# A change to a kernel

A Trainium2 kernel in Tile. Each change is traced through the code before it is run; then its result is given, and at the end why.

## The inputs

From the reference program:

~~~python
D_MODEL = 1024
BATCH = 1
SEQ = 256
DEPTH = 1
MIX_WIDTH = D_MODEL
RWKV_WIDTH = MIX_WIDTH // 2
POOL_WIDTH = MIX_WIDTH - RWKV_WIDTH
HEAD_SIZE = 64
N_HEADS = RWKV_WIDTH // HEAD_SIZE
D_DECAY_LORA = max(32, int(round(1.8 * RWKV_WIDTH ** 0.5 / 32)) * 32)
D_AAA_LORA = max(32, int(round(1.8 * RWKV_WIDTH ** 0.5 / 32)) * 32)
D_GATE_LORA = max(32, int(round(0.6 * RWKV_WIDTH ** 0.8 / 32)) * 32)
POOL_WINDOWS = (2, 4, 8, 16)
N_POOL_GROUPS = len(POOL_WINDOWS)
POOL_GROUP = POOL_WIDTH // N_POOL_GROUPS
D_FF = 256 * ((8 * D_MODEL // 3 + 255) // 256)
SPLIT_SIZES = (RWKV_WIDTH, RWKV_WIDTH, RWKV_WIDTH, D_DECAY_LORA, D_AAA_LORA, D_GATE_LORA, POOL_WIDTH)
RWKV_COLS = sum(SPLIT_SIZES[:6])
IN_COLS = sum(SPLIT_SIZES)
RMS_EPS = 1e-6
GN_EPS = 64e-5
L2_EPS = 1e-12
MIX_WIDTH_2 = D_MODEL
HEAD_DIM = 64
SWA_Q_HEADS = 8
SWA_KV_HEADS = 2
SWA_GROUP = SWA_Q_HEADS // SWA_KV_HEADS
WINDOW = 128
BLOCK = 128
DIFF_HEADS = 4
DIFF_VDIM = 2 * HEAD_DIM
Q_BLOCK = 128
def setup_inputs(seed=0):
    out = dict(first_inputs(seed))
    for name, value in second_inputs(seed + 1).items():
        if name != "x":
            out[name + "_2"] = value
    return out
def setup_inputs(seed=0):
    import zlib
    import numpy as np
    out = dict(_drawn_inputs(seed))
    spreads = {}
    factors = {'w_lora_up': 5.965,
     'a0': 3.165,
     'ln_b': 2.758,
     'g_mix_2': 3.094,
     'sinks_2': 8.0,
     'g_diff_2': 5.406,
     'g_cross_2': 8.0,
     'g_mem_2': 8.0,
     'g_mlp_2': 9.703,
     'g_final_2': 7.953}
    for name, (base, spread) in spreads.items():
        noise = np.random.default_rng([zlib.crc32(name.encode()), seed]).standard_normal(out[name].shape)
        drawn = base * np.exp(spread * noise) if base else spread * noise
        out[name] = __import__('jax').numpy.asarray(drawn.astype(out[name].dtype))
    for name, factor in factors.items():
        out[name] = (out[name] * factor).astype(out[name].dtype)
    return out
~~~

## The kernel

This version passes the check below. Parts that the changes do not touch are left out, as marked.

~~~python
import math
from contextlib import ExitStack
import concourse.bass as bass
import concourse.tile as tile
from concourse import mybir
from concourse._compat import with_exitstack
F32 = mybir.dt.float32
F32R = mybir.dt.float32r
BF16 = mybir.dt.bfloat16
I32 = mybir.dt.int32
AF = mybir.ActivationFunctionType
ALU = mybir.AluOpType
AX = mybir.AxisListType
PSUM = bass.MemoryType.PSUM
DRAM = bass.MemoryType.DRAM
P = 128
S = 256
D = 1024
KC = D // P
FF = 2816
FC = FF // P
FF2 = 4096
FC2 = FF2 // P
NPAIR = 4
CH = 64
NCH = S // CH
KAPPA = math.exp(-0.5)
LAM_INIT = 0.8 - 0.6 * math.exp(-0.3 * 0)
# ... lines 29 to 35 stand in the diff
_o = 0
for _n in _VEC1024:
    PC[_n] = _o
    _o += 8
for _n in _VEC512:
    PC[_n] = _o
    _o += 4
for _n in ("mu_r", "mu_k", "mu_v"):
    PC[_n] = _o
    _o += 4
for _n, _w in (("mu_wa", 1), ("mu_g", 1), ("g_diff_2", 1), ("lams", 4), ("sinks", 8)):
    PC[_n] = _o
    _o += _w
NPC = _o
# ... lines 50 to 60 left out
NCR = _o
QC = {"wl": (0, 512), "al": (512, 1024), "gl": (1024, 1536)}
NQ = 1536
# ... lines 64 to 71 left out
T_FFN_UP = tiles_of([(0, 8)], [(128 * i, 128 * i + 128) for i in range(FC)])
T_FFN_UP1 = [(0, 4, 0, 128), (4, 4, 0, 128)] + T_FFN_UP[1:]
T_FFN_DN = tiles_of([(0, 8), (8, 8), (16, 6)], [(128 * i, 128 * i + 128) for i in range(8)])
T_WIN = tiles_of([(0, 8)], W_IN_COLS)
T_OUT = [(k0, 4, c, c + 256) for k0 in (4, 0) for c in range(0, 1024, 256)]
T_OUT2 = [(k0, 4, c, c + 256) for k0 in (0, 4) for c in range(0, 1024, 256)]
# ... lines 78 to 83 left out
)
T_CQ = tiles_of([(0, 8)], [(128 * i, 128 * i + 128) for i in range(8)])
T_CKV = tiles_of([(0, 4), (4, 4)], [(1024 + 256 * i, 1280 + 256 * i) for i in range(4)]) + tiles_of(
    [(0, 8)], [(128 * i, 128 * i + 128) for i in range(8)]
)
T_UP = tiles_of([(0, 8)], [(128 * i, 128 * i + 128) for i in range(FC2)])
T_DN = tiles_of([(8 * k, 8) for k in range(4)], [(128 * i, 128 * i + 128) for i in range(8)])
class Stream:
    def __init__(self, nc, pools, ap, tiles):
        self.nc, self.pools, self.ap, self.tiles = nc, pools, ap, list(tiles)
        self.at, self.off, self.ready = 0, 0, []
    def load(self):
        nc = self.nc
        raw_pool, hi_pool, lo_pool = self.pools
        k0, nk, c0, c1 = self.tiles[self.at]
        self.at += 1
        w = c1 - c0
        n = nk * w
        raw = raw_pool.tile([P, WT], F32, tag="raw", name="raw")
        nc.sync.dma_start(raw[:, :n], self.ap[self.off : self.off + P * n].rearrange("(p n) -> p n", p=P))
        self.off += P * n
        hi = hi_pool.tile([P, WT], F32R, tag="hi", name="hi")
        lo = lo_pool.tile([P, WT], F32R, tag="lo", name="lo")
        nc.scalar.copy(hi[:, :n], raw[:, :n])
        nc.vector.tensor_tensor(lo[:, :n], raw[:, :n], hi[:, :n].bitcast(F32), op=ALU.subtract)
        view = lambda t: t[:, :n].rearrange("p (k c) -> p k c", k=nk)
        self.ready.append((k0, nk, view(hi), view(lo)))
    def next(self):
        if not self.ready:
            self.load()
        return self.ready.pop(0)
@with_exitstack
def tile_kernel(ctx: ExitStack, tc: tile.TileContext, a, out: bass.AP, dump=None):
    nc = tc.nc
    ctx.enter_context(tc.manual_schedule(engines={mybir.EngineType.PE}))
    V, A, G, PE = nc.vector, nc.scalar, nc.gpsimd, nc.tensor
    cons = ctx.enter_context(tc.tile_pool(name="cons", bufs=1))
    act = ctx.enter_context(tc.tile_pool(name="act", bufs=3))
    tmp = ctx.enter_context(tc.tile_pool(name="tmp", bufs=2))
    wraw = ctx.enter_context(tc.tile_pool(name="wraw", bufs=3))
    whi = ctx.enter_context(tc.tile_pool(name="whi", bufs=4))
    wlo = ctx.enter_context(tc.tile_pool(name="wlo", bufs=4))
    ps_mm = ctx.enter_context(tc.tile_pool(name="ps_mm", bufs=4, space=PSUM))
    ps_sm = ctx.enter_context(tc.tile_pool(name="ps_sm", bufs=4, space=PSUM))
    dram = ctx.enter_context(tc.tile_pool(name="dram", bufs=1, space=DRAM))
    wpools = (wraw, whi, wlo)
    def bank(pool=None, name="bank"):
        pool = pool or ps_sm
        return pool.tile([P, 512], F32, tag="b", name=name)
    def mmbank():
        return bank(ps_mm, "mmb")
    par = cons.tile([P, NPC], F32, name="par")
# ... lines 136 to 138 left out
    def pv(name, j=0, w=1):
        return par[:, PC[name] + j : PC[name] + j + w]
# ... lines 141 to 153 left out
    def lookup(name, *args, **kw):
        if table["set"] != name:
            load = A.preload_act_table_set(name).ins
            for u in table["users"]:
                tc.add_manual_dep(load, u.name, NOSYNC, reason="table set")
            table.update(set=name, load=load, users=[])
        ins = A.activation(*args, **kw).ins
        tc.add_manual_dep(ins, table["load"].name, NOSYNC, reason="table set")
        table["users"].append(ins)
        return ins
    SIGTANH = "sigmoid_and_others"
# ... lines 165 to 169 left out
        lookup(LNEXP, l, mean, AF.Ln, bias=EPS[eps])
        lookup(LNEXP, y, l, AF.Exp, scale=-0.5)
# ... lines 172 to 174 left out
        V.scalar_tensor_tensor(t, mean, float(eps), y, op0=ALU.add, op1=ALU.mult)
        V.tensor_tensor(t, t, y, op=ALU.mult)
# ... lines 177 to 179 left out
    def split(dst, j, src, scale=None, lo=None):
        eng = lo or V
        hi, lo = dst[:, j, 0, :], dst[:, j, 1, :]
# ... lines 183 to 190 left out
    class SumSq:
# ... lines 192 to 195 left out
        def add(self, src, scale=None):
            split = self.split and self.at == KC - 1
            dst = self.acc
            if split:
                dst = self.last = tmp.tile([P, S], F32, tag="ss_last", name="ss_last")
            elif self.at:
                dst = tmp.tile([P, S], F32, tag="ss_sq", name="ss_sq")
# ... lines 203 to 206 left out
            else:
                t = tmp.tile([P, S], F32, tag="ss_t", name="ss_t", bufs=1)
                G.tensor_scalar(t, src, scale, None, op0=ALU.mult)
                G.tensor_tensor(dst, t, t, op=ALU.mult)
            if self.at and not split:
                self.tail = G.tensor_tensor(self.acc, self.acc, dst, op=ALU.add).ins
            self.at += 1
        def g_mean_into(self, dst, ones, first, last):
            PE.matmul(dst, lhsT=ones, rhs=self.acc, start=first, stop=last and self.last is None, skip_group_check=True)
            yield
            if self.last is not None:
                PE.matmul(dst, lhsT=ones, rhs=self.last, start=False, stop=last, skip_group_check=True)
        def mean_into(self, *args):
            for _ in self.g_mean_into(*args):
                pass
        def mean(self):
            b = bank()
            self.mean_into(b[:, :S], cgv("ones"), True, True)
            return b[:, :S]
    def mm3(dst, hi, lo, x, k, first, last):
        xh, xl = x[:, k, 0, :], x[:, k, 1, :]
# ... lines 228 to 233 stand in the diff
            k0, nk, hi, lo = st.next()
            for k in range(nk):
                mm3(dst, hi[:, k, :m], lo[:, k, :m], x, k0 + k, k0 + k == 0, k0 + k == KC - 1)
                yield
            done = k0 + nk
    def proj_tile(st, x, dst, m=P):
        for _ in g_proj(st, x, dst, m):
            pass
    class Filler:
        def __init__(self, *gens):
            self.gens = list(gens)
        def __call__(self, n):
            while n > 0 and self.gens:
                try:
                    next(self.gens[0])
                    n -= 1
                except StopIteration:
                    self.gens.pop(0)
        def drain(self):
# ... lines 253 to 259 stand in the diff
            s.add(xj, g)
    HS = CH * CH + CH
    NU = NPAIR * NCH
    def rows(d, h):
        return d[:, h, 0 : CH * CH].rearrange("u (s t) -> s u t", t=CH)
    def blocks(d):
        fl = d.rearrange("u h n -> (u h n)")
        return bass.AP(fl.tensor, fl.offset, [[HS // 4, P], [CH, 16], [1, 16]])
    def units(tl):
        return tl.rearrange("p a (c t) -> p (a c) t", t=CH)
    dZs = [dram.tile([NU, 2, HS], F32, name=f"dZ{i}") for i in range(2)]
    def zero_blocks(pool):
        zt = pool.tile([64, CH], F32, name="zt", bufs=1)
        behind(G.memset(zt, 0.0).ins, marks["pool"])
        for dZ in dZs:
            for h in range(2):
                G.dma_start(rows(dZ, h), zt[:, None, :].to_broadcast((64, NU, CH)))
    xa = new_act("xa")
    ss = SumSq()
    sg1 = Stream(nc, wpools, a["g1"], T_FFN_UP1)
    su1 = Stream(nc, wpools, a["u1"], T_FFN_UP)
    for j in range(KC):
        if j % 2 == 0:
            nc.sync.dma_start(xT[:, j : j + 2, :], a["x"][:, j : j + 2, :])
        split(xa, j, xT[:, j, :], pv("ffn1_norm", j))
        ss.add(xT[:, j, :])
        if j in (1, 3):
            sg1.load()
    su1.load()
    nc.sync.dma_start(cg, a["cg"])
    marks = {}
    def behind(ins, mark):
        tc.add_manual_dep(ins, mark.name, NOSYNC, reason="order")
    def swiglu(x, norm, sg, su, n_dn, xnew, gain, ss, mid=None, late=1, early=None):
        sd = Stream(nc, wpools, a[n_dn], T_FFN_DN)
        with tc.tile_pool(name="h", bufs=1) as hp, tc.tile_pool(name="ht", bufs=2) as ht:
# ... lines 296 to 318 stand in the diff
                    gated(f, bg, bu)
                    if early:
                        next(early, None)
# ... lines 322 to 333 stand in the diff
        b = bank()
        for t in range(2):
            PE.matmul(b[:, t : t + 1], lhsT=rs[0:1, t * P : (t + 1) * P], rhs=one1, start=True, stop=True)
        r = tmp.tile([P, 2], F32, tag=name, name=name, bufs=1)
        V.tensor_copy(r, b[:, :2])
        return r
    def g_proj_n(st, x, banks, ntile):
        for i in range(ntile):
            k0, nk, hi, lo = st.next()
            for t in range(2):
                dst = banks[t]
                for k in range(nk):
                    xh, xl = (x[:, k0 + k, s, t * P : (t + 1) * P] for s in (0, 1))
                    f, l = k0 + k == 0, k0 + k == KC - 1
                    PE.matmul(dst, lhsT=xh, rhs=hi[:, k, :], start=f, stop=False, skip_group_check=True)
                    PE.matmul(dst, lhsT=xl, rhs=hi[:, k, :], start=False, stop=False, skip_group_check=True)
                    PE.matmul(dst, lhsT=xh, rhs=lo[:, k, :], start=False, stop=l, skip_group_check=True)
                    yield
    def proj_n(st, x, banks, ntile):
        for _ in g_proj_n(st, x, banks, ntile):
# ... lines 354 to 356 left out
    def memory_operand():
        nonlocal mg
        mg = new_act("mg")
        with tc.tile_pool(name="memp", bufs=2) as mp:
# ... lines 361 to 369 left out
    def g_memory_values(st, rmN, Vm):
        for j in range(4):
            bs = [mmbank(), mmbank()]
# ... lines 373 to 380 left out
    def g_out_first(st, src, banks):
        for q in range(4):
            k0, nk, hi, lo = st.next()
# ... lines 384 to 388 left out
    def out_second(st, src, banks, scale, gain, xnew, ss):
        for q in range(4):
            k0, nk, hi, lo = st.next()
            for jj in range(2):
                for k in range(nk):
                    js = slice(jj * P, (jj + 1) * P)
                    mm3(banks[q][:, jj * S : (jj + 1) * S], hi[:, k, js], lo[:, k, js], src, k0 + k, False, k == nk - 1)
            for jj in range(2):
                j = 2 * q + jj
                residual(j, banks[q][:, jj * S : (jj + 1) * S], scale, gain(j), xnew, [(s, None) for s in ss])
    xb = new_act("xb")
    ss0, ss = ss, SumSq(split=True)
    swiglu(xa, lambda: rsqrt(ss0.mean(), 1e-6), sg1, su1, "d1", xb, lambda j: pv("mix_norm", j), [(ss, None)], early=memory_operand(), late=2)
    y = None
    xc = None
    kv_ctx = ExitStack()
    with ExitStack() as rs_ctx:
        rk = rs_ctx.enter_context(tc.tile_pool(name="rk", bufs=1))
        early = ExitStack()
        re_ = early.enter_context(tc.tile_pool(name="re", bufs=1))
        rt = early.enter_context(tc.tile_pool(name="rt", bufs=16))
        def big(name, pool=None):
            return (pool or rk).tile([P, NPAIR, S], F32, name=name)
# ... lines 412 to 422 stand in the diff
            return qm[:, QC[name][0] : QC[name][1]]
        def hmm(dst, lhsT, rhs, first=True, last=True):
            for h in range(2):
# ... lines 426 to 448 stand in the diff
        G.memset(tw[32:33], 1.0)
        sgl = re_.tile([P, S], F32, name="sgl")
        sig = re_.tile([P, 2, 512], F32, name="sig")
        pair = [{} for _ in range(NPAIR)]
        oka = rk.tile([P, NPAIR], F32, name="oka")
        G.tensor_scalar(oka, pv("k_a", 0, NPAIR), -1.0, 1.0, op0=ALU.mult, op1=ALU.add)
        def g_proj_one(nm, p):
            b = mmbank()
# ... lines 457 to 463 stand in the diff
                pair[p]["sq"] = sq
        def proj_one(nm, p):
            for _ in g_proj_one(nm, p):
                pass
        def cum_part(p):
            bcum = bank()
            cs = slice(p * P, (p + 1) * P)
            for t in range(2):
                PE.matmul(bcum[:, t * 256 : (t + 1) * 256], lhsT=sig[:, t, cs], rhs=crv("uu"), start=True, stop=True)
            cum = bcum.rearrange("p (t e s) -> p t e s", t=2, e=2)
            Di, Dv, De = t256("Di"), t256("Dv"), t256("De")
            v2 = lambda x: x.rearrange("p (t s) -> p t s", t=2)
            dm = t256("dm", NCH)
            lookup(LNEXP, v2(Di), cum[:, :, 0, :], AF.Exp, scale=-KAPPA)
            lookup(LNEXP, v2(Dv), cum[:, :, 0, :], AF.Exp, scale=KAPPA)
            lookup(LNEXP, v2(De), cum[:, :, 1, :], AF.Exp, scale=-KAPPA)
            lookup(
# ... lines 481 to 484 left out
                scale=KAPPA,
            )
            V.tensor_tensor(f[:, p, 0 : NCH - 1], c4(Di)[:, 0 : NCH - 1, CH - 1], dm[:, 1:NCH], op=ALU.mult)
            pair[p].update(Di=Di, Dv=Dv, De=De)
        def key_part(p):
            q = pair[p]
            kp = q["mu_k"]
            bs = bank()
# ... lines 493 to 502 stand in the diff
            ms = t256("ms")
            A.activation(ms, bs[:, :S], AF.Relu, bias=EPS[-L2EPS])
            rn = rsqrt(ms, L2EPS)
            kk = t256("kk")
# ... lines 507 to 515 stand in the diff
            t4 = t256("t4")
            V.scalar_tensor_tensor(t4, bs[:, S:], 64.0, vT[:, p, :], op0=ALU.mult, op1=ALU.mult)
# ... lines 518 to 551 stand in the diff
        proj_one("mu_k", 0)
        early_fill = Filler(g_proj_one("mu_r", 0), g_proj_one("mu_v", 0))
        early_fill(9)
        for t in range(2):
            bz = bank()
            PE.matmul(bz, lhsT=tw[:33, t * P : (t + 1) * P], rhs=qv("wl")[:33], start=True, stop=True)
            lookup(SIGTANH, sig[:, t, :], bz, AF.Sigmoid)
            early_fill(1)
        for p in range(NPAIR):
            cs = slice(p * P, (p + 1) * P)
# ... lines 562 to 568 stand in the diff
        early_fill.drain()
        cum_part(0)
        for p in range(NPAIR):
            if p + 1 < NPAIR:
                proj_one("mu_k", p + 1)
                key_part(p)
                proj_one("mu_r", p + 1)
                if p:
                    score_part(p - 1)
                cum_part(p + 1)
                proj_one("mu_v", p + 1)
                if p:
# ... lines 581 to 593 stand in the diff
                score_part(p - 1)
                blocks_out(0, p)
                pool_proj(1)
                form_part(p - 1)
                bonus_part(p)
                pool_proj(0)
                score_part(p)
                blocks_out(p, p + 1)
                form_part(p)
        y = new_act("y")
        early.close()
# ... lines 605 to 611 stand in the diff
        banks_out = []
        def g_wout():
            banks_out.extend(mmbank() for _ in range(4))
            yield from g_out_first(st_out, y, banks_out)
        def window_mean(g_):
            pp, win = pooled(g_), 2 << g_
            cur, sh = pp, 1
            while sh < win:
                nx = t256("pw")
                G.tensor_copy(nx[:, :sh], cur[:, :sh])
                G.tensor_tensor(nx[:, sh:], cur[:, sh:], cur[:, : S - sh], op=ALU.add)
                cur = nx
                sh *= 2
            G.tensor_tensor(cur[:, :win], cur[:, :win], crv("icnt")[:, g_ * 16 : g_ * 16 + win], op=ALU.mult)
            G.tensor_scalar(cur[:, win:], cur[:, win:], 1.0 / win, None, op0=ALU.mult)
            G.tensor_tensor(pp, cur, pp, op=ALU.subtract)
        def g_pool_mix():
            for g_ in range(4):
                bm = bank()
# ... lines 631 to 633 left out
        for g_ in range(4):
            window_mean(g_)
        st_kv = Stream(nc, wpools, a["ckv"], T_CKV)
        fill = Filler(g_memory_values(st_kv, rmN, Vm), g_pool_mix(), g_memory_keys(st_kv, rm, KmT), g_wout())
# ... lines 638 to 646 left out
        for t in range(2, 16):
            prv = pr[:, : t * t].rearrange("p (j s) -> p j s", j=t)
            V.tensor_tensor(
                prv,
                TU[:, 0:t, 0:t].rearrange("p s j -> p j s"),
                AU[:, 0:t, t][:, None, :].to_broadcast((P, t, t)),
                op=ALU.mult,
            )
            V.tensor_reduce(TU[:, t, 0:t], prv, axis=AX.X, op=ALU.add)
        GU = small(2)
        V.tensor_copy(GU, TU.rearrange("p a b -> p b a"))
        TG = []
        for dZ, src in zip(dZs, (TU, GU)):
            A.dma_start(blocks(dZ), src)
        for i, dZ in enumerate(dZs):
            t_ = tgg[:, 4 * i : 4 * i + 4]
            for h in range(2):
                A.dma_start(units(t_[h * 64 : (h + 1) * 64]), rows(dZ, h))
            TG.append(t_)
        T16, G16 = TG
        G64 = tgg[:, 8:12]
        HB = NPAIR * S // 2
        halves = [slice(0, 2), slice(2, 4)]
        def flat(tl):
# ... lines 671 to 715 stand in the diff
            return b, b[:, :S].rearrange("p (n t) -> p n t", t=CH)
        def t4(name):
            return t256(name).rearrange("p (n t) -> p n t", t=CH)
        def norm_one(c, bY):
            yc = t256("yc")
            A.copy(yc, bY[:, :S])
            def centre():
                b2 = bank()
                PE.matmul(b2[:, :S], lhsT=crv("cen"), rhs=yc, start=True, stop=True)
                ysq = t256("ysq")
                A.activation(ysq, b2[:, :S], AF.Square)
                def variance():
                    b3 = bank()
                    PE.matmul(b3[:, :S], lhsT=crv("bd"), rhs=ysq, start=True, stop=True)
                    rg = rsqrt(b3[:, :S], 64e-5)
                    cc = slice(c * CH, (c + 1) * CH)
                    yn = t256("yn")
                    V.tensor_tensor(yn, b2[:, :S], rg, op=ALU.mult)
                    ynv = yn.rearrange("p (n t) -> p n t", t=CH)
                    V.tensor_tensor(ynv, ynv, gl[:, :, cc], op=ALU.mult)
                    V.tensor_tensor(ynv, ynv, gb[:, :, cc], op=ALU.add)
                    A.copy(y[:, 0:4, 0, cc], ynv)
# ... lines 738 to 808 stand in the diff
    ssc = ss
    cosT = kvp.tile([P, S], F32, name="cosT")
    sinT = kvp.tile([P, S], F32, name="sinT")
    def rope_tables():
        with tc.tile_pool(name="rope", bufs=1) as rp:
            posi = rp.tile([P, S], I32, name="posi")
            A.dma_start(posi, a["pos"].partition_broadcast(P))
            ang = rp.tile([P, S], F32, name="ang")
            n = rp.tile([P, S], F32, name="n")
            t = rp.tile([P, S], F32, name="t")
            yield
            behind(V.tensor_copy(ang, posi).ins, marks["dve"])
            V.tensor_scalar(ang, ang, cgv("invf"), None, op0=ALU.mult)
            yield
            MAGIC = 12582912.0
            V.tensor_scalar(n, ang, 1.0 / (2 * PI), None, op0=ALU.mult)
            yield
            V.tensor_scalar(n, n, MAGIC, None, op0=ALU.add)
            yield
# ... lines 828 to 855 left out
    def difference_weight():
        with tc.tile_pool(name="lam", bufs=1) as rp:
# ... lines 858 to 868 left out
            V.tensor_scalar(gd, pv("g_diff_2"), 1.0 - LAM_INIT, None, op0=ALU.mult)
    xd = new_act("xd")
    ss, ssg = SumSq(split=True), SumSq(split=True)
# ... lines 872 to 876 left out
    with ExitStack() as at_ctx:
        ak = at_ctx.enter_context(tc.tile_pool(name="ak", bufs=1))
        at = at_ctx.enter_context(tc.tile_pool(name="at", bufs=2))
# ... lines 880 to 883 left out
        st = Stream(nc, wpools, a["win2"], T_IN2)
        def rope(b, pool, name, bufs=None):
            t1 = at.tile([P, S], F32, tag="ro1", name="ro1")
            V.tensor_tensor(t1, b[:, :S], crs, op=ALU.mult)
            t2 = at.tile([P, S], F32, tag="ro2", name="ro2")
# ... lines 889 to 907 left out
        V.tensor_tensor(crs, cosT, rho, op=ALU.mult)
        srs = ak.tile([P, S], F32, name="srs")
        V.tensor_tensor(srs, sinT, rho, op=ALU.mult)
# ... lines 911 to 932 left out
        def exps(bs, negm):
            e = at.tile([P, 2, 384], F32, tag="e", name="e")
            den = at.tile([P, 2, 2], F32, tag="den", name="den")
            for h in range(2):
                for bl_ in range(2):
                    lookup(
                        LNEXP, e[:, h, BLK[bl_]], bs[h][:, BLK[bl_]], AF.Exp,
                        bias=negm[:, h, bl_ : bl_ + 1], scale=0.125, accum_out=den[:, h, bl_ : bl_ + 1],
# ... lines 941 to 951 left out
        def swa_scores(g, q):
            bs = [scores(q, kaM, h, 0) for h in range(2)]
# ... lines 954 to 975 left out
        def swa_out(g):
            bO = mmbank()
            for h in range(2):
                pT = unit[g][h]
                sl = slice(h * 64, h * 64 + 64)
# ... lines 981 to 983 left out
        def diff_scores(h, q, kM):
            bs = [scores(q, kM, c, 1) for c in range(2)]
# ... lines 986 to 1068 left out
        st = Stream(nc, wpools, a["wout2"], T_OUT2)
# ... lines 1070 to 1088 left out
        ss = SumSq(fast=True)
        out_second(st, o2, banks, 1.0, lambda j: pv("g_cross_2", j), xe, [ss])
        o3 = new_act("o3")
        st = Stream(nc, wpools, a["cq"], T_CQ)
# ... lines 1093 to 1146 left out
        rstd = rsqrt(ss.mean(), 1e-5)
# ... lines 1148 to 1164 left out
        st = Stream(nc, wpools, a["co"], T_OUT2)
        banks = [mmbank() for _ in range(4)]
        fw = Filler(g_out_first(st, o3, banks))
# ... lines 1168 to 1176 left out
        xf = new_act("xf")
        ss = SumSq(fast=True)
        out_second(st, o3, banks, 1.0, lambda j: pv("g_mlp_2", j), xf, [ss])
    kv_ctx.close()
    with tc.tile_pool(name="h2", bufs=1) as hp, tc.tile_pool(name="ht", bufs=2) as ht:
        h = hp.tile([P, FC2, 2, S], F32R, name="h2")
        st = Stream(nc, wpools, a["up"], T_UP)
        sd = Stream(nc, wpools, a["dn"], T_DN)
# ... lines 1185 to 1200 stand in the diff
            G.tensor_tensor(h[:, f_, 1, :], hf, h[:, f_, 0, :].bitcast(F32), op=ALU.subtract)
        ss = SumSq(split=True)
        bm = bank()
# ... lines 1204 to 1217 stand in the diff
        for j0, j1, eng, q in ((0, 2, V, nc.sync), (2, 5, V, A), (5, 8, G, nc.sync)):
            js = slice(j0, j1)
            eng.tensor_tensor(og[:, 1, js, :], og[:, 0, js, :], rstd[:, None, :].to_broadcast((P, j1 - j0, S)), op=ALU.mult)
            q.dma_start(out[:, js, :], og[:, 1, js, :])
def _pack(w, tiles):
    import numpy as np
    w = w.reshape(w.shape[0] // P, P, w.shape[1])
    return np.concatenate([w[k0 : k0 + nk, :, c0:c1].transpose(1, 0, 2).reshape(-1) for k0, nk, c0, c1 in tiles])
def _constants():
# ... lines 1227 to 1229 left out
    put = lambda arr, tab, name, v: arr.__setitem__((slice(None), slice(*tab[name])), np.asarray(v, f).reshape(P, -1))
# ... lines 1231 to 1245 left out
    cr = np.zeros((P, NCR), f)
    same = (p[:, None] // 64) == (p[None, :] // 64)
# ... lines 1248 to 1255 left out
    t2 = p[None, :] % 64
# ... lines 1257 to 1261 left out
def _layout(i):
# ... lines 1263 to 1266 left out
    par = np.zeros((P, NPC), f)
    def put(name, v, rows=P):
# ... lines 1269 to 1272 left out
    mu = c("mu_shift")[0]
# ... lines 1274 to 1283 left out
    qm = np.zeros((P, NQ), f)
# ... lines 1285 to 1313 left out
    rows = np.concatenate(
# ... lines 1315 to 1339 left out
~~~

## The check

Each version is built for the chip and then run in the instruction-level simulator with its race detector on. The run must end, and the outputs must be finite and agree with the reference within bounds. A version can fail by a data race, a semaphore race, a deadlock, NaN or inf, wrong values, a read of memory that it has not written, or a refusal by the build. The simulator fills memory that was never written with NaN and refuses most reads of bytes that still belong to an earlier tile. Tile gives a tile its slot at its first write; tiles of one tag take their slots in the order in which the code first writes them, while other ready work may be reordered; a deadlock over slots is found when the kernel is built.

## Change 1, to the kernel above

~~~diff
--- before.py
+++ after.py
@@ -29,7 +29,7 @@
 PI = math.pi
 WT = 1024
 L2EPS = 1e-24 / 64
-FILL = (76, 10, 1, 1, 1, 1, 1, 2, 2, 1)
+FILL = (88, 6, 1, 1, 1, 2, 2, 2, 4)
 _VEC1024 = ["ffn1_norm", "mix_norm", "ffn2_norm", "final_norm", "g_mix_2", "g_cross_2", "g_mem_2", "g_mlp_2", "g_final_2"]
 _VEC512 = ["a0", "k_k", "k_a", "r_k", "ln_w", "ln_b", "pool_scale"]
 PC = {}
@@ -228,6 +228,30 @@
         PE.matmul(dst, lhsT=hi, rhs=xh, start=first, stop=False, skip_group_check=True)
         PE.matmul(dst, lhsT=hi, rhs=xl, start=False, stop=False, skip_group_check=True)
         PE.matmul(dst, lhsT=lo, rhs=xh, start=False, stop=last, skip_group_check=True)
+    def mm2(b, hi, lo, x, k, first, last):
+        PE.matmul(b, lhsT=hi, rhs=x[:, k].rearrange("p i t -> p (i t)"), start=first, stop=False, skip_group_check=True)
+        PE.matmul(b[:, :S], lhsT=lo, rhs=x[:, k, 0, :], start=False, stop=last, skip_group_check=True)
+    def both(dst, b):
+        A.copy(dst, b[:, :S])
+        V.tensor_tensor(dst, dst, b[:, S:], op=ALU.add)
+    def wide_tile(st, x, b):
+        k0, nk, hi, lo = st.next()
+        for k in range(nk):
+            mm2(b, hi[:, k, :], lo[:, k, :], x, k0 + k, k0 + k == 0, k0 + k == KC - 1)
+        if k0 + nk < KC:
+            wide_tile(st, x, b)
+    def down(st, n, x, last):
+        b = mmbank()
+        for _ in range(n):
+            k0, nk, hi, lo = st.next()
+            for k in range(k0, k0 + nk):
+                ws = hi[:, k - k0, :], lo[:, k - k0, :], x, k, k == 0, k == x.shape[1] - 1
+                if last:
+                    mm3(b[:, :S], *ws)
+                else:
+                    mm2(b, *ws)
+            yield
+        yield b[:, :S] if last else b
     def g_proj(st, x, dst, m=P):
         done = 0
         while done < KC:
@@ -253,7 +277,8 @@
             self(1 << 30)
     def residual(j, ps, scale, gain, xnew, ss, ssgain=None):
         xj = xT[:, j, :]
-        V.scalar_tensor_tensor(xj, ps, float(scale), xj, op0=ALU.mult, op1=ALU.add)
+        for i in range(0, ps.shape[1], S):
+            V.scalar_tensor_tensor(xj, ps[:, i : i + S], float(scale), xj, op0=ALU.mult, op1=ALU.add)
         if xnew is not None:
             split(xnew, j, xj, gain)
         for s, g in ss:
@@ -296,23 +321,25 @@
             h = hp.tile([P, FC, 2, S], F32R, name="h")
             def gated(f, bg, bu):
                 gt = ht.tile([P, S], F32, tag="f_g", name="f_g")
-                V.tensor_tensor(gt, bg[:, :S], rstd, op=ALU.mult)
+                both(gt, bg)
+                V.tensor_tensor(gt, gt, rstd, op=ALU.mult)
                 sl = ht.tile([P, S], F32, tag="f_s", name="f_s")
                 marks["act"] = lookup(SILU, sl, gt, AF.Silu)
                 marks["pool"] = G.tensor_tensor(sl, sl, rstd, op=ALU.mult).ins
                 hf = ht.tile([P, S], F32, tag="f_h", name="f_h")
-                marks["dve"] = V.tensor_tensor(hf, bu[:, :S], sl, op=ALU.mult).ins
+                both(hf, bu)
+                marks["dve"] = V.tensor_tensor(hf, hf, sl, op=ALU.mult).ins
                 A.copy(h[:, f, 0, :], hf)
                 G.tensor_tensor(h[:, f, 1, :], hf, h[:, f, 0, :].bitcast(F32), op=ALU.subtract)
             wait = []
             for f in range(FC):
                 bg, bu = mmbank(), bank()
-                proj_tile(sg, x, bg[:, :S])
+                wide_tile(sg, x, bg)
                 if f == late:
                     rstd = norm()
                     for w in wait:
                         gated(*w)
-                proj_tile(su, x, bu[:, :S])
+                wide_tile(su, x, bu)
                 if f < late:
                     wait.append((f, bg, bu))
                 else:
@@ -322,12 +349,9 @@
             if mid:
                 mid()
             for j in range(KC):
-                b = mmbank()
-                for _ in range(3):
-                    k0, nk, hi, lo = sd.next()
-                    for k in range(nk):
-                        mm3(b[:, :S], hi[:, k, :], lo[:, k, :], h, k0 + k, k0 + k == 0, k0 + k == FC - 1)
-                residual(j, b[:, :S], 0.5, gain(j), xnew, [(s, g(j) if g else None) for s, g in ss])
+                for b in down(sd, 3, h, j == KC - 1):
+                    pass
+                residual(j, b, 0.5, gain(j), xnew, [(s, g(j) if g else None) for s, g in ss])
     one1 = cons.tile([1, 1], F32, name="one1")
     G.memset(one1, 1.0)
     def per_token(rs, name):
@@ -412,11 +436,11 @@
         def t256(name, w=S):
             return rt.tile([P, w], F32, tag="t", name=name)
         cr = rk.tile([P, NCR], F32, name="cr")
-        A.dma_start(cr, a["cr"])
+        behind(A.dma_start(cr, a["cr"]).ins, marks["act"])
         qm = re_.tile([P, NQ], F32, name="qm")
-        A.dma_start(qm, a["qm"])
+        behind(A.dma_start(qm, a["qm"]).ins, marks["act"])
         wp = rk.tile([P, 512], F32, name="wp")
-        A.dma_start(wp, a["wp"])
+        behind(A.dma_start(wp, a["wp"]).ins, marks["act"])
         def crv(name):
             return cr[:, CR[name][0] : CR[name][1]]
         def qv(name):
@@ -426,23 +450,31 @@
                 sl = slice(h * 64, h * 64 + 64)
                 PE.matmul(dst[sl], lhsT=lhsT[sl], rhs=rhs[sl], start=first, stop=last, skip_group_check=True)
         st = Stream(nc, wpools, a["win"], T_WIN)
-        def shift(ps, np_, mu, dst):
+        omu = rk.tile([P, PC["g_diff_2"] - PC["mu_r"]], F32, name="omu")
+        G.tensor_scalar(omu, par[:, PC["mu_r"] : PC["g_diff_2"]], -1.0, 1.0, op0=ALU.mult, op1=ALU.add)
+        def shift(ps, np_, col, dst):
             p = t256("sh_p", S + 1)
             G.memset(p[:np_, 0:1], 0.0)
             V.tensor_tensor(p[:np_, 1:], ps, rstd[:np_], op=ALU.mult)
             d = t256("sh_d")
-            G.tensor_tensor(d[:np_], p[:np_, :S], p[:np_, 1:], op=ALU.subtract)
-            V.scalar_tensor_tensor(dst, d[:np_], mu, p[:np_, 1:], op0=ALU.mult, op1=ALU.add)
+            o = col - PC["mu_r"]
+            A.mul(d[:np_], p[:np_, 1:], omu[:np_, o : o + 1])
+            V.scalar_tensor_tensor(dst, p[:np_, :S], par[:np_, col : col + 1], d[:np_], op0=ALU.mult, op1=ALU.add)
         def c4(ap):
             return ap.rearrange("p (c t) -> p c t", c=NCH)
         def bc(m, n=NCH):
             return m[:, None, :].to_broadcast((P, n, m.shape[1]))
+        own = [slice(h * 64, h * 64 + 64) for h in range(2)]
+        other = own[::-1]
+        def stack(name, pool=None):
+            return (pool or rk).tile([P, 2, NPAIR, NCH, CH], F32, name=name)
+        tgg = act.tile([P, 16, S], F32, tag="act", name="tgg")
+        lr, vT = tgg[:, 0:4], tgg[:, 4:8]
         aq = [rk.tile([P, 2, S], F32, name=f"aq{p}") for p in range(NPAIR)]
-        bh, kh, vT = big("bh", re_), big("kh", re_), big("vT", re_)
+        bk = re_.tile([P, NPAIR, NCH, 2, CH], F32, name="bk")
         gl, gb = big("gl"), big("gb")
         f = rk.tile([P, NPAIR, NCH], F32, name="f")
-        Vn, Bn, Kn = big("Vn"), big("Bn"), big("Kn")
-        AbT, AkT, MbT, MkT = big("AbT"), big("AkT"), big("MbT"), big("MkT")
+        BK, SV, AA, MM = stack("BK"), stack("SV"), stack("AA"), stack("MM")
         pwa = re_.tile([P, S], F32, name="pwa")
         pgl = re_.tile([P, S], F32, name="pgl")
         tw = re_.tile([P, S], F32, name="tw")
@@ -457,7 +489,7 @@
             yield from g_proj(st, xb, b[:, :S])
             dst = vT[:, p, :] if nm == "mu_v" else t256(nm)
             pair[p][nm] = dst
-            shift(b[:, :S], P, pv(nm, p), dst)
+            shift(b[:, :S], P, PC[nm] + p, dst)
             if nm == "mu_k":
                 sq = t256("sq")
                 A.activation(sq, dst, AF.Square, scale=pv("k_k", p))
@@ -493,10 +525,11 @@
             q["bs"] = bs
             PE.matmul(bs[:, :S], lhsT=crv("bd"), rhs=q["sq"], start=True, stop=True)
             t2 = t256("t2")
-            A.activation(t2, bh[:, p, :], AF.Identity, bias=oka[:, p : p + 1], scale=pv("k_a", p))
+            A.activation(t2, lr[:, p, :], AF.Identity, bias=oka[:, p : p + 1], scale=pv("k_a", p))
             kf = t256("kf")
             V.tensor_tensor(kf, t2, kp, op=ALU.mult)
-            G.tensor_tensor(kh[:, p, :], kf, q["Dv"], op=ALU.mult)
+            for h, o in enumerate(own):
+                G.tensor_tensor(bk[o, p, :, 1 - h, :], c4(kf)[o], c4(q["Dv"])[o], op=ALU.mult)
             t3 = t256("t3")
             V.scalar_tensor_tensor(t3, q["mu_r"], pv("r_k", p), kf, op0=ALU.mult, op1=ALU.mult)
             q["t3"] = t3
@@ -507,9 +540,10 @@
             V.scalar_tensor_tensor(kk, kp, pv("k_k", p), rn, op0=ALU.mult, op1=ALU.mult)
             V.scalar_tensor_tensor(aq[p][:, 0, :], kk, -0.125, q["De"], op0=ALU.mult, op1=ALU.mult)
             t1 = t256("t1")
-            V.scalar_tensor_tensor(t1, kk, 0.125, bh[:, p, :], op0=ALU.mult, op1=ALU.mult)
-            G.tensor_tensor(bh[:, p, :], t1, q["Dv"], op=ALU.mult)
-            V.tensor_tensor(aq[p][:, 1, :], q["mu_r"], q["Di"], op=ALU.mult)
+            V.scalar_tensor_tensor(t1, kk, 0.125, lr[:, p, :], op0=ALU.mult, op1=ALU.mult)
+            for h, o in enumerate(own):
+                G.tensor_tensor(bk[o, p, :, h, :], c4(t1)[o], c4(q["Dv"])[o], op=ALU.mult)
+            G.tensor_tensor(aq[p][:, 1, :], q["mu_r"], q["Di"], op=ALU.mult)
         def bonus_part(p):
             bs = pair[p]["bs"]
             PE.matmul(bs[:, S:], lhsT=crv("bd"), rhs=pair[p]["t3"], start=True, stop=True)
@@ -518,34 +552,40 @@
             V.scalar_tensor_tensor(gb[:, p, :], t4, pv("ln_b", p), gl[:, p, :], op0=ALU.add, op1=ALU.mult)
             A.mul(gl[:, p, :], gl[:, p, :], pv("ln_w", p))
         def score_part(p):
-            bb, bk2 = bank(), bank()
             aqc = aq[p].rearrange("p e (c t) -> p e c t", c=NCH)
-            for lhs, b in ((bh, bb), (kh, bk2)):
-                bvw = b.rearrange("p (c e t) -> p c e t", c=NCH, e=2)
-                for c in range(NCH):
-                    hmm(bvw[:, c], lhs[:, p, c * CH : (c + 1) * CH], aqc[:, :, c, :])
-            for b, dA, dM in ((bb, AbT, MbT), (bk2, AkT, MkT)):
-                bvw = b.rearrange("p (c e t) -> p c e t", c=NCH, e=2)
-                V.tensor_tensor(c4(dA[:, p, :]), bvw[:, :, 0, :], bc(crv("ms")), op=ALU.mult)
-                V.tensor_tensor(c4(dM[:, p, :]), bvw[:, :, 1, :], bc(crv("mi")), op=ALU.mult)
+            bs = [bank().rearrange("p (c e t) -> p c e t", c=NCH, e=2) for _ in own]
+            for c in range(NCH):
+                for h, o in enumerate(own):
+                    PE.matmul(bs[h][:, c], lhsT=bk[o, p, c].rearrange("p i t -> p (i t)"), rhs=aqc[o, :, c, :], start=True, stop=True, skip_group_check=True)
+            for h, bvw in enumerate(bs):
+                V.tensor_tensor(AA[:, h, p], bvw[:, :, 0, :], bc(crv("ms")), op=ALU.mult)
+                A.copy(MM[:, h, p], bvw[:, :, 1, :])
+                G.tensor_tensor(MM[:, h, p], MM[:, h, p], bc(crv("mi")), op=ALU.mult)
         def form_part(p):
             bn1, bn2 = bank(), mmbank()
-            for src, b, o in ((vT, bn2, 0), (bh, bn1, 0), (kh, bn1, S)):
+            n1 = bn1.rearrange("p (h c t) -> p h c t", h=2, c=NCH)
+            for i in range(2):
                 for c in range(NCH):
-                    hmm(b[:, o + c * CH : o + (c + 1) * CH], src[:, p, c * CH : (c + 1) * CH], crv("id2"))
-            A.copy(Vn[:, p, :], bn2[:, :S])
-            A.copy(Bn[:, p, :], bn1[:, :S])
-            A.copy(Kn[:, p, :], bn1[:, S:])
+                    for h, o in enumerate(own):
+                        e = i ^ h
+                        PE.matmul(n1[own[e], h, c], lhsT=bk[o, p, c, e], rhs=crv("id2")[o], start=True, stop=True, skip_group_check=True)
+            A.copy(BK[:, :, p], n1)
+            n2 = bn2[:, :S].rearrange("p (c t) -> p c t", c=NCH)
+            for c in range(NCH):
+                for h, o in enumerate(own):
+                    PE.matmul(n2[other[h], c], lhsT=c4(vT[:, p, :])[o, c], rhs=crv("id2")[o], start=True, stop=True, skip_group_check=True)
+            for h in range(2):
+                A.copy(SV[other[h], h, p], n2[other[h]])
         dA = dram.tile([NU, 2, HS], F32, name="dA")
         def blocks_out(p0, p1):
             for h in range(2):
-                A.dma_start(rows(dA, h)[:, NCH * p0 : NCH * p1], units(AbT[h * 64 : (h + 1) * 64, p0:p1]))
+                A.dma_start(rows(dA, h)[:, NCH * p0 : NCH * p1], AA[own[h], h, p0:p1].rearrange("p a c t -> p (a c) t"))
         bwa, bgl = mmbank(), mmbank()
         proj_tile(st, xb, bwa[:64, :S], 64)
         proj_tile(st, xb, bgl[:96, :S], 96)
         rstd = rsqrt(ss.mean(), 1e-6)
-        shift(bwa[:64, :S], 64, par[:64, PC["mu_wa"] : PC["mu_wa"] + 1], pwa[:64])
-        shift(bgl[:96, :S], 96, par[:96, PC["mu_g"] : PC["mu_g"] + 1], pgl[:96])
+        shift(bwa[:64, :S], 64, PC["mu_wa"], pwa[:64])
+        shift(bgl[:96, :S], 96, PC["mu_g"], pgl[:96])
         rm = rsqrt(memss.mean(), 1e-5, name="rs_m", pool=rk)
         lookup(SIGTANH, tw[:32], pwa[:32], AF.Tanh)
         lookup(SIGTANH, sgl[:96], pgl[:96], AF.Sigmoid)
@@ -562,7 +602,7 @@
             ba = bank()
             PE.matmul(ba[:, :S], lhsT=qv("al")[32:64, cs], rhs=pwa[32:64], start=True, stop=True)
             PE.matmul(ba[:, S:], lhsT=qv("gl")[:96, cs], rhs=sgl[:96], start=True, stop=True)
-            lookup(SIGTANH, bh[:, p, :], ba[:, :S], AF.Sigmoid, bias=pv("a0", p))
+            lookup(SIGTANH, lr[:, p, :], ba[:, :S], AF.Sigmoid, bias=pv("a0", p))
             A.copy(gl[:, p, :], ba[:, S:])
             early_fill(1)
         rmN = per_token(rm, "rmN")
@@ -581,13 +621,13 @@
                     form_part(p - 1)
                 bonus_part(p)
             else:
-                tgg = act.tile([P, 16, S], F32, tag="act", name="tgg")
                 def pooled(g_):
                     return tgg[:, 8 + g_, :]
                 def pool_proj(g_):
                     b = mmbank()
                     proj_tile(st, xb, b[:, :S])
-                    V.tensor_tensor(pooled(g_), b[:, :S], rstd, op=ALU.mult)
+                    A.copy(pooled(g_), b[:, :S])
+                    G.tensor_tensor(pooled(g_), pooled(g_), rstd, op=ALU.mult)
                 pool_proj(3)
                 key_part(p)
                 pool_proj(2)
@@ -605,7 +645,6 @@
         kvp = kv_ctx.enter_context(tc.tile_pool(name="kvp", bufs=1, side="right"))
         KmT = kvp.tile([P, KC, S], F32, name="KmT")
         Vm = kvp.tile([P, 2, D], F32, name="Vm")
-        rl = rs_ctx.enter_context(tc.tile_pool(name="rl", bufs=1))
         rt = rs_ctx.enter_context(tc.tile_pool(name="rt2", bufs=8))
         r2k = rs_ctx.enter_context(tc.tile_pool(name="r2k", bufs=6))
         st_out = Stream(nc, wpools, a["wout"], T_OUT)
@@ -671,45 +710,52 @@
             return tl.rearrange("p a b -> p (a b)") if len(tl.shape) == 3 else tl
         def n8(tl):
             return flat(tl).rearrange("p (n t) -> p n t", t=CH)
+        def per_head(tl):
+            return lambda h, n: n8(tl)[own[h], n]
         def products(lhsT, rhs):
             b = bank()
             bv = b.rearrange("p (n t) -> p n t", t=CH)
             for n in range(8):
-                hmm(bv[:, n], n8(lhsT)[:, n], n8(rhs)[:, n])
+                for h, o in enumerate(own):
+                    PE.matmul(bv[o, n], lhsT=lhsT(h, n), rhs=n8(rhs)[o, n], start=True, stop=True, skip_group_check=True)
                 if n % 4 == 3:
                     fill(1)
             return b
         def half(name):
             return r2k.tile([P, HB], F32, tag="t", name=name)
-        Y16 = rl.tile([P, NPAIR, S], F32, name="Y16")
+        def u16(ap):
+            return ap.rearrange("p a c t -> p (a c) t")
+        Y16 = []
         for q in halves:
-            G.tensor_tensor(n8(Y16[:, q, :]), n8(AbT[:, q, :]), bc(crv("m16"), 8), op=ALU.mult)
-        for q in halves:
-            G.tensor_tensor(n8(AbT[:, q, :]), n8(AbT[:, q, :]), bc(crv("m32"), 8), op=ALU.mult)
+            Y16.append(half("Y16"))
+            for h, o in enumerate(own):
+                V.tensor_tensor(n8(Y16[-1])[o], u16(AA[o, h, q]), bc(crv("m16"), 8)[o], op=ALU.mult)
+        for h, o in enumerate(own):
+            G.tensor_tensor(u16(AA[o, h]), u16(AA[o, h]), bc(crv("m32"), NPAIR * NCH)[o], op=ALU.mult)
         fill(FILL[0])
         P1 = []
-        for q in halves:
-            b = products(Y16[:, q, :], T16[:, q, :])
+        for i, q in enumerate(halves):
+            b = products(per_head(Y16[i]), T16[:, q, :])
             P1.append(half("P1"))
             A.copy(P1[-1], b)
         fill(FILL[1])
         T32, G32 = [], []
         for i, q in enumerate(halves):
-            b = products(P1[i], G16[:, q, :])
+            b = products(per_head(P1[i]), G16[:, q, :])
             G32.append(half("G32"))
             V.tensor_tensor(G32[i], b, flat(G16[:, q, :]), op=ALU.add)
-            b = products(G16[:, q, :], P1[i])
+            b = products(per_head(G16[:, q, :]), P1[i])
             T32.append(half("T32"))
             V.tensor_tensor(T32[i], b, flat(T16[:, q, :]), op=ALU.add)
         fill(FILL[2])
         P2 = []
         for i, q in enumerate(halves):
-            b = products(AbT[:, q, :], T32[i])
+            b = products(lambda h, n: AA[own[h], h, 2 * i + n // NCH, n % NCH, :], T32[i])
             P2.append(half("P2"))
             A.copy(P2[-1], b)
         fill(FILL[3])
         for i, q in enumerate(halves):
-            b = products(P2[i], G32[i])
+            b = products(per_head(P2[i]), G32[i])
             V.tensor_tensor(flat(G64[:, q, :]), b, G32[i], op=ALU.add)
         def half_bank():
             b = bank()
@@ -738,71 +784,63 @@
                     V.tensor_tensor(y[:, 0:4, 1, cc], ynv, y[:, 0:4, 0, cc].bitcast(F32), op=ALU.subtract)
                 return variance
             return centre
-        def scores_of_values(c):
-            b, bR = half_bank()
-            cc = slice(c * CH, (c + 1) * CH)
-            for p in range(NPAIR):
-                hmm(bR[:, p], AkT[:, p, cc], Vn[:, p, cc], p == 0, c == 0)
-            fill(1)
-            return bR
-        bR = scores_of_values(0)
+        for p in range(NPAIR):
+            for h, o in enumerate(own):
+                A.copy(AA[o, h, p], c4(aq[p][:, 0, :])[o])
         Sst = None
         centre = None
         for c in range(NCH):
             cc = slice(c * CH, (c + 1) * CH)
             more = c < NCH - 1
-            if Sst is not None:
-                for p in range(NPAIR):
-                    hmm(bR[:, p], aq[p][:, 0, cc], Sst[:, p, :], False, True)
-                fill(FILL[9])
+            _, bR = half_bank()
+            for p in range(NPAIR):
+                for h in range(2):
+                    rows_ = slice(0, P) if Sst is not None else other[h]
+                    PE.matmul(bR[own[h], p], lhsT=AA[rows_, h, p, c], rhs=SV[rows_, h, p, c], start=True, stop=True, skip_group_check=True)
             R = t4("R")
             V.tensor_copy(R, bR)
             bYf, bY = half_bank()
-            for p in range(NPAIR):
-                hmm(bY[:, p], Vn[:, p, cc], MkT[:, p, cc], p == 0, False)
-                if Sst is not None:
-                    hmm(bY[:, p], Sst[:, p, :], aq[p][:, 1, cc], False, False)
+            if Sst is not None:
+                for p in range(NPAIR):
+                    hmm(bY[:, p], Sst[:, p, :], aq[p][:, 1, cc], p == 0, False)
             fill(FILL[4])
             _, bSA = half_bank()
             for p in range(NPAIR):
                 hmm(bSA[:, p], G64[:, p, cc], R[:, p])
-            SA = t4("SA")
-            V.tensor_copy(SA, bSA)
+            for h, o in enumerate(own):
+                (A.copy if h else V.tensor_copy)(SV[o, h, :, c, :], bSA[o])
             variance = centre() if centre else None
+            if more and Sst is not None:
+                Sf = t4("Sf")
+                fb = f[:, :, c][:, :, None].to_broadcast((P, NPAIR, CH))
+                G.tensor_tensor(Sf, Sst, fb, op=ALU.mult)
+            fill(FILL[5])
             if more:
-                fb = f[:, :, c][:, :, None].to_broadcast((P, NPAIR, CH))
-                if Sst is not None:
-                    Sf = t4("Sf")
-                    G.tensor_tensor(Sf, Sst, fb, op=ALU.mult)
                 _, bS = half_bank()
                 for p in range(NPAIR):
-                    hmm(bS[:, p], Kn[:, p, cc], Vn[:, p, cc], p == 0, False)
-            fill(FILL[5])
-            if more:
-                for p in range(NPAIR):
-                    hmm(bS[:, p], Bn[:, p, cc], SA[:, p], False, True)
+                    for h, o in enumerate(own):
+                        PE.matmul(bS[o, p], lhsT=BK[:, h, p, c], rhs=SV[:, h, p, c], start=True, stop=True, skip_group_check=True)
                 Snew = t4("Sst")
+                fb = f[:, :, c][:, :, None].to_broadcast((P, NPAIR, CH))
                 V.tensor_tensor(Snew, bS, fb, op=ALU.mult)
                 if Sst is not None:
                     V.tensor_tensor(Snew, Snew, Sf, op=ALU.add)
+                for h, o in enumerate(own):
+                    (A.copy if h else V.tensor_copy)(SV[o, h, :, c + 1, :], Snew[o])
             for p in range(NPAIR):
-                hmm(bY[:, p], SA[:, p], MbT[:, p, cc], False, True)
+                for h, o in enumerate(own):
+                    PE.matmul(bY[o, p], lhsT=SV[:, h, p, c], rhs=MM[:, h, p, c], start=p == 0 and Sst is None, stop=True, skip_group_check=True)
             centre = norm_one(c, bYf)
             if variance:
                 variance()
+            fill(FILL[6])
             if more:
-                bR = scores_of_values(c + 1)
                 Sst = Snew
-            fill(FILL[6])
         fill(FILL[7])
         variance = centre()
         fill(FILL[8])
         variance()
         fill.drain()
-        if dump:
-            for nm, t_ in (("gl", gl), ("gb", gb), ("AbT", AbT), ("T16", T16), ("G16", G16), ("G64", G64), ("kh", kh), ("bh", bh), ("vT", vT), ("Vn", Vn)):
-                if nm in dump:
-                    nc.sync.dma_start(dump[nm], t_)
     xc = new_act("xc")
     ss = SumSq(fast=True)
     out_second(st_out, y, banks_out, 1.0, lambda j: pv("ffn2_norm", j), xc, [ss])
@@ -1185,16 +1223,17 @@
         ahead = []
         for f_ in range(3):
             ahead.append(mmbank())
-            proj_tile(st, xf, ahead[f_][:, :S])
+            wide_tile(st, xf, ahead[f_])
         rstd = rsqrt(ss.mean(), 1e-5)
         for f_ in range(FC2):
             if f_ < 3:
                 b = ahead[f_]
             else:
                 b = mmbank()
-                proj_tile(st, xf, b[:, :S])
+                wide_tile(st, xf, b)
             u = ht.tile([P, S], F32, tag="f_g", name="u")
-            V.scalar_tensor_tensor(u, b[:, :S], 0.0, rstd, op0=ALU.max, op1=ALU.mult)
+            both(u, b)
+            V.scalar_tensor_tensor(u, u, 0.0, rstd, op0=ALU.max, op1=ALU.mult)
             hf = ht.tile([P, S], F32, tag="f_h", name="hf")
             A.activation(hf, u, AF.Square)
             A.copy(h[:, f_, 0, :], hf)
@@ -1204,14 +1243,10 @@
         g_mean = ss.g_mean_into(bm[:, :S], cgv("ones"), True, True)
         og = act.tile([P, 2, KC, S], F32, tag="act", name="og")
         for j in range(KC):
-            b = mmbank()
-            for i in range(4):
-                k0, nk, hi, lo = sd.next()
-                for k in range(nk):
-                    mm3(b[:, :S], hi[:, k, :], lo[:, k, :], h, k0 + k, k0 + k == 0, k0 + k == FC2 - 1)
+            for i, b in enumerate(down(sd, 4, h, j == KC - 1)):
                 if j == KC - 1 and i == 2:
                     next(g_mean)
-            residual(j, b[:, :S], 1.0, None, None, [(ss, None)])
+            residual(j, b, 1.0, None, None, [(ss, None)])
             A.mul(og[:, 0, j, :], xT[:, j, :], pv("g_final_2", j))
         next(g_mean, None)
         rstd = rsqrt(bm[:, :S], 1e-5)
~~~

### Trace

1. Hunks in order.
- `FILL`: nine entries.
- `mm2`, `both`, `wide_tile`, `down`: matmuls over a whole 512-column bank, with the halves summed afterwards.
- `residual`: loops over the bank halves.
- `gated` and the swiglu loops use the new helpers.
- The `cr`/`qm`/`wp` DMAs are ordered behind `marks["act"]`.
- `omu`, the `shift` rewrite, `tgg` allocated earlier with `lr` and `vT` inside it, and new `bk`, `BK`, `SV`, `AA`, `MM`.
- `g_proj_one` passes a column index.
- `key_part` writes `bk` per head.
- `score_part`, `form_part`, `blocks_out`: new layouts.
- The sigmoid writes `lr`.
- `pool_proj` goes through ScalarE and GpSimd.
- Pool `rl` is removed.
- `products` takes a callable; `Y16` moves to `r2k`.
- The chunk loop uses stacked 128-row matmuls.
- The last MLP uses `wide_tile`, `both`, `down`.

2. `mm2`. Is the sum unchanged? At k=0, `PE.matmul(b, lhsT=hi, ..., start=first)` writes all 512 columns, which is one bank. Columns 0:256 collect hi·xh + lo·xh and columns 256:512 collect hi·xl: the three terms of `mm3`. `T_FFN_UP1` starts with (0,4) and (4,4), and `if k0 + nk < KC` fetches the second tile. In `both`, VectorE reads `dst`, which `A.copy` wrote, so the two reads of the bank are ordered by that dependency.

3. `down`. For n=3 the tiles cover k=0..21 and `x.shape[1] - 1` is 21. For n=4 the last k is 31. The final yield is the bank, so `residual` adds two halves for j<7 and one for j=7. With n=4, i runs 0..4 and `i == 2` fires once. The largest `FILL` index still used is 8, within nine entries.

4. `shift`. The old value was mu·(prev − cur) + cur; the new one is prev·mu + cur·(1−mu), which is equal. `omu` has 4+4+4+1+1 = 14 columns. `mu_wa` gives o=12 and `mu_g` gives o=13, both inside.

5. `tgg` slot. Tag "act" has 3 slots. The first write of `tgg` moves up to the early projections, when `mg` and `xb` are live and `xa` has had its last read in the first swiglu, so a slot is free. `T16` and `G16` later overwrite `tgg[:, 0:8]`; the last reads of `lr` (`key_part`) and `vT` (`form_part`, `bonus_part`) are traced before that. `G64` overwrites `pooled`. The values filler yields 4×2×2×4 = 64 times inside `g_proj_n`, so `fill(88)` reaches `g_pool_mix` first. The rest of those generator bodies is left out.

6. Layout. `bk[o, p, :, h, :]` holds b and `bk[o, p, :, 1 - h, :]` holds k, together covering every element. In `score_part` the lhsT columns are `(i t)`, so `bs[h]` has b-scores on `own[h]` and k-scores on `other[h]`. `blocks_out` reads `AA[own[h], h]`, the old `AbT`. Both heads write all 128 partitions from different row tiles, and `bank() ... for _ in own` gives each its own bank. That closes the bank question here.

7. `form_part`, bank `bn1`. The row tile follows `o = own[h]`; the output partitions follow `own[e]` with `e = i ^ h`.
- i=0, c=0: h=0 rows 0–63 write partitions 0–63; h=1 rows 64–127 write 64–127.
- i=0, c=3, h=1: rows 64–127 write partitions 64–127, columns 448–511.
- i=1, c=0, h=0, the next instruction: rows 0–63 write partitions 64–127, columns 0–63.
- i=1, c=0, h=1: rows 64–127 write partitions 0–63, which rows 0–63 wrote three instructions earlier.

Is anything between them? Both writers are TensorE and no reader of `bn1` intervenes; `A.copy(BK[:, :, p], n1)` comes after all sixteen matmuls. Tile gives two TensorE instructions on one bank queue order only. The Trainium skill, "TensorE: Matmul & The Clock Gate", states that matmuls start and end in order, but also that matmuls in different row groups run concurrently, starting a few nanoseconds apart. The Trainium skill, "PSUM — Partial Sum Buffer", states that different row tiles may not access one bank together, that software must synchronise them, and that such writes of one tiling mode into one bank × quadrant collide. The removed `hmm` form sent rows h only to partitions h, so a quadrant had a single row tile. Here quadrants 2–3 receive both row tiles back to back, unsynchronised: a bank conflict at the seam from i=0 to i=1, first in `form_part(0)`.

8. `bn2`. `n2[other[h], c]` sends rows 0–63 to partitions 64–127 and rows 64–127 to partitions 0–63 for every c. Each quadrant keeps one row tile, and operand and output starts are 0 or 64. It fills `SV[other[h], h, p]` for all chunks.

9. Chunk loop.
- c=0: `rows_ = other[h]` reads k-scores and V, both written; the output `own[h]` again has one row tile per quadrant.
- `SV[o, h, :, 0, :]` then takes SA, before `bS` and `bY` read all 128 rows.
- c=1..3: `SV[o, h, :, c + 1, :]` from the previous trip holds the state and `AA[o, h, p]` holds a, copied after the `P2` products. `bR` is a·S plus the k-score term; SA overwrites the state after `bR` has read it.
- `bS` is BK'·SV, with b against SA on `own[h]` and k against V on `other[h]`, matching step 7's `e`.
- `bR` and `bS` use `start=True` on every matmul and accumulate nothing.
- `bY` at c=0: p=0 starts on each half and clears the bits; p=1..3 overwrite cleared columns. At c≥1 the `hmm` group sets the bits and the second group adds with `start` false.

The values follow the old algebra. The 128-row matmuls on `bY` share rows with the earlier 64-row ones and belong to another tiling.

10. `r2k`, 6 slots. First writes: Y16₀, Y16₁, P1₀, P1₁, G32₀, T32₀ fill six. G32₁ and T32₁ take the `Y16` slots, whose last readers are the `P1` products. P2₀ and P2₁ take the `P1` slots, last read by the T32 products. Each release is traced before the write that needs it, so no cycle forms.

11. Space and operands. `rk` goes from nine 4 KiB tiles to two plus four of 8 KiB, +4 KiB. `re` drops from 12 to 8 KiB for these tiles, and `rl` (4 KiB) goes. Both phases net only `omu`. The new GpSimd operands (`bk`, `aq`, `MM`, `pooled`, `AA`, `omu` among them) are all in SBUF; `MM` and `pooled` leave PSUM through `A.copy`. Each new VectorE instruction takes at most one PSUM input, and per-head ones slice both inputs with the same `o`.

12. Weighing. Shapes, slots, written-bits, first reads and arithmetic close in steps 2–6 and 8–11. The open fault is step 7: TensorE runs in the written order under `manual_schedule`, so the seam exists on every schedule and for all four pairs. The columns are disjoint, so an address-based comparison alone could miss it, which leaves room for a pass. The forecast is a PSUM bank conflict in `bn1`, reported as a data race.

Verdict before the run: it fails with a data race (chance of passing: 33 in 100).

### Result

The version failed with a data race.

~~~text
PsumBankConflict: PSUM bank conflict (core 0): PE WRITE(bank_2754) and the earlier PE WRITE(bank_2754) both use PSUM bank 4, partitions 64-95, and nothing orders them: the earlier instruction is PE instruction #1383 and engine PE is only synchronized with PE instructions through #1348. PSUM collision: two Tensor Engine matmuls from different row tiles (stationary operands at SBUF partitions 64 and 0, tiling mode 64x64) write the same PSUM bank quadrant (partitions 64-127 and 64-127) without ordering. The PE array runs different row tiles of one tiling mode concurrently; on trn2 this is NRT error 1004 (PSUM_COLLISION) at 4 or more fp32 columns per matmul and silently wrong sums at 1-2 columns.
Prior Instruction I-2763 :  PE Matmult out=[dt.float32@bank_2754_set+33216:[[512, 64], [1, 64]]] in=[dt.float32@cr_2127_set+57600:[[896, 64], [1, 64]], dt.float32@bk_2140_set+131520:[[2048, 64], [1, 64]]] start_tensor_calc=True stop_tensor_calc=True tile_size=(64, 64) tile_position=(64, 64) 
Current Instruction I-2764 :  PE Matmult out=[dt.float32@bank_2754_set+32768:[[512, 64], [1, 64]]] in=[dt.float32@cr_2127_set+256:[[896, 64], [1, 64]], dt.float32@bk_2140_set+64:[[2048, 64], [1, 64]]] start_tensor_calc=True stop_tensor_calc=True tile_size=(64, 64) tile_position=(0, 64) 
~~~

## Trying a fix

Step 7 found this: bank_2754 is `bn1`. The earlier I-2763 (tile_position (64, 64), +33216) is i=0, c=3, h=1; I-2764 ((0, 64), +32768) is i=1, c=0, h=0, both on partitions 64-127. A repair must give each head's row tile its own bank.

~~~diff
--- before.py
+++ after.py
@@ -563,18 +563,16 @@
                 G.tensor_tensor(MM[:, h, p], MM[:, h, p], bc(crv("mi")), op=ALU.mult)
         def form_part(p):
-            bn1, bn2 = bank(), mmbank()
-            n1 = bn1.rearrange("p (h c t) -> p h c t", h=2, c=NCH)
+            bn = [b.rearrange("p (i c t) -> p i c t", i=2, c=NCH) for b in (bank(), mmbank())]
             for i in range(2):
                 for c in range(NCH):
                     for h, o in enumerate(own):
                         e = i ^ h
-                        PE.matmul(n1[own[e], h, c], lhsT=bk[o, p, c, e], rhs=crv("id2")[o], start=True, stop=True, skip_group_check=True)
-            A.copy(BK[:, :, p], n1)
-            n2 = bn2[:, :S].rearrange("p (c t) -> p c t", c=NCH)
+                        PE.matmul(bn[h][own[e], 0, c], lhsT=bk[o, p, c, e], rhs=crv("id2")[o], start=True, stop=True, skip_group_check=True)
             for c in range(NCH):
                 for h, o in enumerate(own):
-                    PE.matmul(n2[other[h], c], lhsT=c4(vT[:, p, :])[o, c], rhs=crv("id2")[o], start=True, stop=True, skip_group_check=True)
+                    PE.matmul(bn[h][other[h], 1, c], lhsT=c4(vT[:, p, :])[o, c], rhs=crv("id2")[o], start=True, stop=True, skip_group_check=True)
             for h in range(2):
-                A.copy(SV[other[h], h, p], n2[other[h]])
+                A.copy(BK[:, h, p], bn[h][:, 0])
+                A.copy(SV[other[h], h, p], bn[h][other[h], 1])
         dA = dram.tile([NU, 2, HS], F32, name="dA")
         def blocks_out(p0, p1):
~~~

Bank h now receives only row tile h: its b and k transposes in columns 0-255, its V transpose in columns 256-511 on `other[h]`. The bank count stays two, one from each pool, and every column read is written. `score_part` already separates heads; `products`, `bR` and the other 64-row groups keep one row tile per quadrant. The remaining risk is a later fault that this stop hid, perhaps in the chunk loop's mixed tilings or in values. Chance of passing: 75 in 100.

The patched version passed the check.

The pass confirms that one bank per row tile removes the conflict and that the outputs, chunk loop included, agree with the reference; the patched version was not run on a chip. This is a cure within two banks, with no wait added between matmuls. It gives up an overlap: each copy into `BK` now follows the value transposes in its bank, and one copy becomes two. The try's "must" is too strict: one bank for the `i = 0` transposes and a second for the `i = 1` and value transposes would also leave one row tile per quadrant in each bank, and a wait at the seam would order the two writes; neither was run. What the try says of the other 64-row groups is read from the printed code; for the lines left out only the run speaks.

## Why change 1 failed

The rule comes from the message and from the Trainium skill, "PSUM — Partial Sum Buffer": different row tiles of one tiling mode may not write one bank × quadrant together, and software must keep them apart.

A chip would be harmed: each matmul writes 64 fp32 columns, and both the message and that skill page give the error from 4 columns up (not run).

The trace in hindsight. Step 7 decided it. The result settles step 12's doubt that disjoint columns might escape the check: the conflict is reported by bank and quadrant. Step 5 rested on left-out generator bodies, and its count of 64 yields assumes two tiles per trip; step 11 rested partly on unprinted pool contents. The failing run stopped at the conflict; the patched version ran to the end with values inside the bounds, which agrees with steps 9 to 11; the bank layout of step 8 is not in the patched version. The trace named no second fault, and none appeared.

To carry over. When a change lets a matmul's output partitions differ from its operand partitions, list the operand start partition of every matmul per bank × quadrant, across loop seams too. Two row tiles of one tiling mode must not write one bank × quadrant unordered: separate PSUM banks or quadrants, or a wait or an explicit drain between them, keep them apart; disjoint columns do not help.
